# A change to a kernel

A Trainium2 kernel in raw Bass. Each change is traced through the code before it is run; then its result is given, and at the end why.

## The inputs

From the reference program:

~~~python
D_MODEL = 1024
BATCH = 1
SEQ = 256
DEPTH = 1
DEC_BATCH = 8
DEC_SEQ = 1
PAST_LEN = 2048
PAGE_SIZE = 128
N_META = 16
D_MIX = 2 * D_MODEL
D_SSM = D_MIX // 2
D_CONF = D_MIX - D_SSM
SSD_HEAD_DIM = 64
SSD_HEADS = D_SSM // SSD_HEAD_DIM
SSD_GROUPS = 2
SSD_STATE = 128
SSD_CONV = 4
SSD_CONV_DIM = D_SSM + 2 * SSD_GROUPS * SSD_STATE
CHUNK = 128
CONF_WIDTH = 31
N_EXPERTS = 32
TOP_K = 4
D_FF = D_MODEL
SWIGLU_LIMIT = 7.0
SWIGLU_ALPHA = 1.702
MOE_BLOCK = 128
EPS = 1e-5
D_IN_PROJ = D_SSM + SSD_CONV_DIM + SSD_HEADS + 2 * D_CONF
kernel_name = 'hymba_ssd_conformer_moe_step'
F32 = jnp.float32
~~~

The reference program's inputs, by name, type and shape:

~~~text
x_prompt: float32 [1, 256, 1024]
x_sample: float32 [8, 1, 1024]
state_ssm: float32 [1, 8, 16, 64, 128]
state_ssd_conv: float32 [1, 8, 3, 1536]
state_conf_conv: float32 [1, 8, 30, 1024]
meta_tokens: float32 [16, 1024]
g_mix: float32 [1, 1024]
w_in: float32 [1, 1024, 4624]
conv_ssd_w: float32 [1, 4, 1536]
conv_ssd_b: float32 [1, 1536]
dt_bias: float32 [1, 16]
a_log: float32 [1, 16]
d_skip: float32 [1, 16]
g_ssd_norm: float32 [1, 1024]
conv_conf_w: float32 [1, 31, 1024]
conv_conf_b: float32 [1, 1024]
ln_conf_g: float32 [1, 1024]
ln_conf_b: float32 [1, 1024]
w_out: float32 [1, 2048, 1024]
g_ffn: float32 [1, 1024]
w_router: float32 [1, 1024, 32]
b_router: float32 [1, 32]
w_gate: float32 [1, 32, 1024, 1024]
b_gate: float32 [1, 32, 1024]
w_up: float32 [1, 32, 1024, 1024]
b_up: float32 [1, 32, 1024]
w_down: float32 [1, 32, 1024, 1024]
b_down: float32 [1, 32, 1024]
g_final: float32 [1024]
~~~

## The kernel

This version passes the check below. Parts that the changes do not touch are left out, as marked.

~~~python
from contextlib import ExitStack
import concourse.bass as bass
from concourse import mybir
from concourse.alu_op_type import AluOpType as ALU
F32 = mybir.dt.float32
I32 = mybir.dt.int32
U32 = mybir.dt.uint32
ACT = mybir.ActivationFunctionType
AX = mybir.AxisListType.X
P = 128
D = 1024
KT = D // P
META, SEQ, NB = 16, 256, 8
TP = META + SEQ
T = TP + NB
TN = SEQ + NB
HEADS, HD, NST, GROUPS = 16, 64, 128, 2
HPG = HEADS // GROUPS
XBC = D + 2 * GROUPS * NST
XT_ = XBC // P
CW, SW = 31, 4
# ... lines 22 to 30 left out
X_TILE, Z_TILE, TILES = 2 * KT, 2 * KT + XT_, 3 * KT + XT_
NCH = TILES // 4
TILE_COLS = ([c + P * m for m in range(KT) for c in (COL_VAL, COL_GATE)] + [COL_X + P * m for m in range(XT_)]
             + [COL_Z + P * m for m in range(KT)])
VEC_PARTS = (("gmx", KT), ("gxb", XT_), ("gsn", KT), ("gcb", KT), ("glg", KT), ("glb", KT), ("gff", KT), ("gxw", SW * XT_),
             ("cw", KT * CW), ("wdt", KT * HEADS), ("wr", KT * NE), ("brt", NE), ("dtb", HEADS), ("aneg", HEADS), ("dsk", KT), ("gfi", KT))
# ... lines 37 to 40 left out
def build(nc, I, O):
    ctx = ExitStack()
    with ctx:
# ... lines 44 to 47 left out
        def view(t, off, *dims):
            n = 1
            for d in dims:
                n *= d
            a = t[:, off:off + n]
            if len(dims) == 1:
                return a
            names = "abc"[:len(dims)]
            return a.rearrange("p (" + " ".join(names) + ") -> p " + " ".join(names),
                               **dict(zip(names, dims)))
        def flat(ap):
            names = " ".join("abcd"[:len(ap.shape) - 1])
            return ap.rearrange(f"p {names} -> p ({names})")
        def bc(ap, axis, n):
            a = ap.unsqueeze(axis)
            s = list(a.shape)
            s[axis] = n
            return a.to_broadcast(s)
        PIECE = 2 * D
        NP = 12
        ring = sb("ring", NP * PIECE)
        extra = sb("extra", 4 * PIECE)
        acts = sb("acts", 16400)
        small = sb("small", 4000)
        ps = ctx.enter_context(nc.psum_tensor("ps", [P, 8, 512], F32))
        PAD = CW - 1 - META
        uT = view(acts, 0, KT, T)
        cbuf = view(acts, 2240, KT, PAD + TP)
        csmp = view(acts, 4528, KT, NB, CW)
        xa = view(acts, 6512, XT_, T)
        xsq = view(acts, 6512, KT, T)
        conv = view(acts, 9872, KT, TN)
        yT = view(acts, 11984, KT, TN)
        xT_in = view(acts, 14096, KT, T)
        accT = xT_in[:, :, META:T]
        ysq = view(acts, 0, KT, TN)
        csq = view(acts, 2240, KT, TN)
        zT = view(ring, 0, KT, TN)
# ... lines 86 to 91 stand in the diff
        dtx = view(ring, 5184, HEADS, HD)
        hT = view(ring, 6208, HEADS, HD)
        btok = view(ring, 7232, GROUPS, NST)
        hT2 = view(ring, 7616, HPG, HD)
        NST_IN = 4
        dtxb = [view(ring, 12288 + D * s, HEADS, HD) for s in range(NST_IN)]
        state = [view(ring, 8192 + D * s, HEADS, HD) for s in range(NST_IN)]
        so = [0]
        def sm(*dims):
            n = 1
            for d in dims:
                n *= d
# ... lines 104 to 106 left out
        ident, tri, tri_s, ones, mean_w = sm(P), sm(P), sm(P), sm(P), sm(P)
# ... lines 108 to 115 left out
        xw, cw = vec("gxw", SW, XT_), vec("cw", KT, CW)
# ... lines 117 to 120 left out
        acum = sm(2, HEADS)
# ... lines 122 to 125 left out
        xsmp, xsprod = sm(XT_, NB, SW), sm(XT_, NB, SW)
        xtail = sm(XT_, SW - 1 + NB)
# ... lines 128 to 133 left out
        cbm = flat(sgt)[:, 0:4 * P].rearrange("p (u t) -> p u t", u=4)
        dec_u = [dte[:, u, 0:HPG] for u in range(4)]
        cdec_u = [dtw[:, u, 0:HPG] for u in range(4)]
# ... lines 137 to 151 left out
        oe, ob, prior = view(acts, 1944, OVER), view(acts, 1968, OVER), view(acts, 1992, OVER)
        ole = view(acts, 2016, OVER, NE)
        SG = view(acts, D + 256, TN)
        S = view(acts, 9872, 3, CAP)
# ... lines 156 to 162 left out
        logit, top8 = view(acts, c0 + 204, 3, NE), view(acts, c0 + 300, 3, 8)
        topf, topw = view(acts, c0 + 324, 3, TOPK), view(acts, c0 + 336, 3, TOPK)
        eq, mask = view(acts, 4400, 3, TOPK, NE), view(acts, c0 + 476, 3, NE)
        tmp96 = view(acts, c0 + 572, 3, NE)
        cntf, nbo, cum = view(acts, c0 + 668, NE), view(acts, c0 + 700, NE), view(acts, c0 + 732, NE)
        oslot = view(acts, c0 + 1037, 3)
        topi = view(acts, c0 + 1040, 3, 8).bitcast(U32)
        zero32 = view(acts, c0 + 1073, NE)
        cnti = view(acts, c0 + 1111, NE + 2).bitcast(I32)
        rsum, nmax = view(acts, c0 + 1105, 3), view(acts, c0 + 1108, 3)
        yo = view(acts, 10928, KT, TN)
        fsq = view(acts, 6512, KT, TN)
# ... lines 175 to 181 stand in the diff
                 "xs_tr dtx_ready dtx_out sh_new sh_y sy_ready yg_ready ysq_ready yvar_mm yr_ready yn_ready "
                 "wo_y_landed wo_conf_landed wo_used wo_mm acc_ready h_tr hsq_ready hr_v hstd_ready xn_ready lg_mm nm_ready topexp "
                 "mask_ready gates_ready lgt_ready lt_mm pos_mm cnt_ready ht_done ht_ready xt_done xt_ready xg_out oh_ready "
                 "rows_zeroed rows_loaded xg_done sg_tr pick_done gp_ready sc_done gate_done g_ready hdn_ready "
                 "y_back p_ready acc_done s_ready rank_ready sg_ready sort_mm order_ready o_list sig_ready gate_used gate_half up_first piece_used o_tab f_ready f_out fsq_ready fss_mm frstd_ready iota_ready").split()
        ev = {n: sem(n) for n in names}
        landed = [sem(f"pair_landed{i}") for i in range(NP // 2)]
        win_landed = [sem(f"win_landed{i}") for i in range(5)]
        st_in = [sem(f"state_landed{s}") for s in range(NST_IN)]
        spread_in = [sem(f"spread_landed{s}") for s in range(NST_IN)]
        sh_out = [sem(f"state_out{s}") for s in range(NST_IN)]
        block = ctx.enter_context(nc.Block())
        WIN_BUF = (0, 1, 2, 3, 4, 0, 1, 2, 3)
        WIN_PLACE = ((extra, 0), (extra, 4096), (ring, 16384), (ring, 20480), (ring, 12288))
        def win(c):
            t, o = WIN_PLACE[WIN_BUF[c]]
            return view(t, o, KT, 512)
        def win_row(c):
            t, o = WIN_PLACE[WIN_BUF[c]]
# ... lines 201 to 207 stand in the diff
        def wout_row(q):
            return view(ring if q < 4 else extra, (16384 if q < 4 else 0) + (q % 4) * PIECE, PIECE)
        def piece(p):
            return view(ring, p * PIECE, 2, D)
        def pair_row(q):
            return view(ring, 2 * q * PIECE, 2 * PIECE)
        LAST_BANK = (6, 4, 2, 6)
        rowsum_d = nc.dram_tensor("row_sums", (2, HEADS, P), F32, kind="Internal").ap()
        dtx_d = nc.dram_tensor("dtx_rows", (NB, D), F32, kind="Internal").ap()
        expert_w = I["w_experts"]
        def expert_pair(e, q):
            return expert_w[bass.ds(e, 1), q].rearrange("o p n -> p (o n)")
        tok = [(0, P), (P, P), (2 * P, NB)]
        NR = CW - 1
        CONV_SETS = ((0, 1), (2, 3), (4, 5, 6, 7))
        ROUNDS = NR * len(CONV_SETS)
        UNIT_R = ((78, 79, 81), (81, 82, 84), (84, 85, 87), (87, 88, 90))
        @block.sync
        def _(sp):
            for h, e_ in enumerate(("x_lo", "x_hi")):
                sp.dma_start(flat(xT_in[:, 4 * h:4 * h + 4, :]), I["x_cm"][:, 4 * T * h:4 * T * (h + 1)]).then_inc(ev[e_], 16)
# ... lines 229 to 234 left out
            def load_state(b):
                sp.dma_start(flat(state[b % NST_IN]), I["state_t"][b]).then_inc(st_in[b % NST_IN], 16)
            load_win(0)
            sp.dma_start(flat(csmp), I["csmp_in"]).then_inc(ev["csmp_loaded"], 16)
            load_win(1)
            load_win(2)
            sp.dma_start(flat(xsmp), I["xsmp_in"]).then_inc(ev["xsmp_loaded"], 16)
            load_win(3)
            load_win(4)
            for c in range(5, NCH):
                sp.wait_ge(ev["win_done"], 4 * (c - 4))
                load_win(c)
                if c == 6:
                    sp.wait_ge(ev["rowsum_ready"], 1)
                    sp.dma_start(rowsum_d.rearrange("c h t -> h c t"), acT[0:HEADS]).then_inc(ev["rowsum_out"], 16)
                    sp.wait_ge(ev["rowsum_out"], 16)
                    sp.dma_start(view(ring, 8192, 4 * D), rowsum_d.rearrange("c h t -> (c h t)").partition_broadcast(P)
                                 ).then_inc(ev["rowsum_landed"], 16)
            sp.wait_ge(ev["win_done"], 4 * 6)
            load_wout(4, ev["wo_conf_landed"])
            load_wout(5, ev["wo_conf_landed"])
            sp.wait_ge(ev["win_done"], 4 * 7)
            load_wout(6, ev["wo_conf_landed"])
            load_wout(7, ev["wo_conf_landed"])
            sp.wait_ge(ev["win_done"], 4 * 8)
            load_wout(0, ev["wo_y_landed"])
            load_wout(1, ev["wo_y_landed"])
            sp.wait_ge(ev["win_done"], 4 * 9)
            load_wout(2, ev["wo_y_landed"])
            load_wout(3, ev["wo_y_landed"])
            def spread(b):
                sp.dma_start(flat(dtxb[b % NST_IN]), dtx_d[b].partition_broadcast(P)).then_inc(spread_in[b % NST_IN], 16)
# ... lines 267 to 270 left out
            sp.dma_start(O["ssm_p_t"], flat(hT)).then_inc(ev["hT_out"], 16)
            sp.wait_ge(ev["dtx_ready"], 1)
            sp.dma_start(dtx_d, flat(dtx[0:NB])).then_inc(ev["dtx_out"], 16)
# ... lines 274 to 276 left out
            for b in range(NB):
                sp.wait_ge(ev["sh_new"], b + 1)
                sp.dma_start(O["ssm_s_t"][b], flat(state[b % NST_IN])).then_inc(sh_out[b % NST_IN], 16)
# ... lines 280 to 324 left out
            for q in range(4):
                sp.wait_ge(ev["f_ready"], 2 * q + 2)
                sp.dma_start(O["y_t"][:, 2 * TN * q:2 * TN * (q + 1)], flat(yo[:, 2 * q:2 * q + 2, :])).then_inc(ev["f_out"], 16)
# ... lines 328 to 331 left out
        def _(g):
            for t, base, op in ((ident, 0, ALU.not_equal), (tri, 0, ALU.is_gt), (tri_s, 0, ALU.is_ge)):
# ... lines 334 to 337 left out
            for t, op in ((ident, ALU.not_equal), (tri, ALU.is_gt), (tri_s, ALU.is_ge)):
# ... lines 339 to 342 left out
            nc.gpsimd.memset(cbuf[:, :, 0:PAD], 0.0).then_inc(ev["consts"], 1)
# ... lines 344 to 355 left out
            for q in range(4):
                g.drain()
                nc.gpsimd.tensor_copy(eye4[32 * q:32 * q + NE, :], ident[32 * q:32 * q + NE, 32 * q:32 * q + NE])
# ... lines 359 to 365 left out
        def _(a):
            act = nc.scalar.activation
            a.dma_start(vecs, I["vecs"]).then_inc(ev["vec_loaded"], 16)
# ... lines 369 to 373 left out
            a.wait_ge(ev["x_lo"], 16)
            for m in range(4):
                act(xsq[:, m, :], xT_in[:, m, :], ACT.Square, scale=1.0 / 32).then_inc(ev["sq_a"], 1)
            a.wait_ge(ev["consts"], 1)
            a.wait_ge(ev["stat_mm"], 1)
            act(xrstd, ps[:, 6, 0:T], ACT.Ln, bias=eps_c)
            a.drain()
            act(xrstd, xrstd, ACT.Exp, scale=-0.5).then_inc(ev["xr_ready"], 1)
            tables(SIGMOID)
            a.wait_ge(ev["vec_loaded"], 16)
            def gate_out(m):
                a.wait_ge(ev["win_done"], 2 * m + 2)
                if m >= 2:
                    a.wait_ge(ev["glu_done"], m - 1)
                act(sgt[:, m % 2, :], ps[:, tile_bank(2 * m + 1), 0:T], ACT.Sigmoid).then_inc(ev["gsig_ready"], 1)
            def first_wide_tap(m):
                a.wait_ge(ev["glu_done"], m + 1)
                act(conv[:, m, 0:SEQ], cbuf[:, m, 0:SEQ], ACT.Identity, scale=cw[:, m, 0:1], bias=gcb[:, m:m + 1]
                    ).then_inc(ev["ctap_ready"], 1)
            gate_out(0)
            gate_out(1)
            first_wide_tap(0)
            first_wide_tap(1)
            tables(LN_EXP)
            a.wait_ge(ev["dt_v"], 1)
            act(dte, dta, ACT.Exp, scale=-1.0).then_inc(ev["dt_exp"], 1)
            act(aneg, aneg, ACT.Exp).then_inc(ev["dt_exp"], 1)
            a.wait_ge(ev["dt_v"], 2)
            act(dta, dtw, ACT.Ln).then_inc(ev["dt_exp"], 1)
            tables(SIGMOID)
            for m in range(2, KT):
# ... lines 405 to 413 stand in the diff
            act(dec[0:META, :], dec[0:META, :], ACT.Exp).then_inc(ev["meta_exp"], 1)
            decays(0)
            decays(1)
            a.dma_start(O["conf_s_t"], flat(csmp)).then_inc(ev["kept_out"], 16)
            a.dma_start(O["conf_p_t"], cbuf[:, :, PAD + TP - (CW - 1):PAD + TP]).then_inc(ev["kept_out"], 16)
            def narrow_first(x):
                b_ = tile_bank(X_TILE + x)
                a.wait_ge(ev["win_done"], X_TILE + x + 1)
                act(xtail[:, x, :], ps[:, b_, TP - (SW - 1):T], ACT.Copy)
                if x == 0:
                    a.wait_ge(ev["xsmp_loaded"], 16)
                act(xsmp[:, x, :, SW - 1], ps[:, b_, TP:T], ACT.Copy).then_inc(ev["xtail_out"], 1)
                act(xa[:, x, 0:TP], ps[:, b_, 0:TP], ACT.Identity, scale=xw[:, SW - 1, x:x + 1], bias=gxb[:, x:x + 1]
                    ).then_inc(ev["xtap_ready"], 1)
            def narrow_silu(x):
                a.wait_ge(ev["xconv_done"], x + 1)
                act(xa[:, x, 0:TP], xa[:, x, 0:TP], ACT.Silu).then_inc(ev["xa_ready"], 1)
# ... lines 431 to 436 stand in the diff
            a.wait_ge(ev["xtail_out"], XT_)
            a.dma_start(O["ssd_p_t"], flat(xtail)).then_inc(ev["kept_out"], 16)
            a.dma_start(O["ssd_s_t"], flat(xsmp)).then_inc(ev["kept_out"], 16)
            def z_tiles(first, last):
                for z in range(first, last):
                    a.wait_ge(ev["win_done"], Z_TILE + z + 1)
                    act(zT[:, z, :], ps[:, tile_bank(Z_TILE + z), 0:TN], ACT.Silu).then_inc(ev["z_out"], 1)
            a.wait_ge(ev["conv_done"], 1)
            z_tiles(0, 2)
            narrow_silu(XT_ - 2)
            narrow_silu(XT_ - 1)
            a.wait_ge(ev["xs_pre"], 1)
            act(xa[:, :, TP:T], xa[:, :, TP:T], ACT.Silu).then_inc(ev["xa_ready"], 1)
# ... lines 450 to 457 left out
            for h in range(2):
                a.wait_ge(ev["yg_ready"], h + 1)
                act(ysq[:, 4 * h:4 * h + 4, 0:SEQ], yT[:, 4 * h:4 * h + 4, 0:SEQ], ACT.Square, scale=1.0 / 32
                    ).then_inc(ev["ysq_ready"], 1)
            for h in range(2):
                a.wait_ge(ev["cent_ready"], h + 1)
                act(flat(csq[:, 4 * h:4 * h + 4, :]), flat(conv[:, 4 * h:4 * h + 4, :]), ACT.Square, scale=1.0 / 32
                    ).then_inc(ev["csq_ready"], 1)
            a.wait_ge(ev["yvar_mm"], 1)
            act(sgt[:, :, 0:SEQ], ps[:, 6, :].rearrange("p (g t) -> p g t", g=GROUPS), ACT.Ln, scale=2.0, bias=eps_c)
            a.drain()
            act(sgt[:, :, 0:SEQ], sgt[:, :, 0:SEQ], ACT.Exp, scale=-0.5).then_inc(ev["yr_ready"], 1)
            a.wait_ge(ev["var_mm"], 1)
            act(rstd3, ps[:, 1, 0:TN], ACT.Ln, bias=eps_c)
            a.drain()
            act(rstd3, rstd3, ACT.Exp, scale=-0.5).then_inc(ev["lr_ready"], 1)
            tables(SILU)
            for m in range(KT):
                a.wait_ge(ev["norm_ready"], m // 4 + 1)
                act(conv[:, m, :], conv[:, m, :], ACT.Silu, scale=glg[:, m:m + 1], bias=glb[:, m:m + 1]
# ... lines 478 to 480 left out
            act(ysq[:, :, SEQ:TN], yT[:, :, SEQ:TN], ACT.Square, scale=1.0 / 32).then_inc(ev["ysq_ready"], 1)
            a.wait_ge(ev["yvar_mm"], 2)
            act(sgt[:, :, SEQ:TN], ps[:, 7, 128:128 + 2 * NB].rearrange("p (g t) -> p g t", g=GROUPS), ACT.Ln, scale=2.0, bias=eps_c)
            a.drain()
            act(sgt[:, :, SEQ:TN], sgt[:, :, SEQ:TN], ACT.Exp, scale=-0.5).then_inc(ev["yr_ready"], 1)
            tables(SQRT)
            def token_major(m):
                a.wait_ge(ev["h_tr"], m + 1)
                act(xn[:, 0:2, P * m:P * (m + 1)], ps[:, 1 + m % 2, 0:2 * P].rearrange("p (j d) -> p j d", j=2), ACT.Copy)
                act(xn[0:NB, 2, P * m:P * (m + 1)], ps[0:NB, 1 + m % 2, 2 * P:3 * P], ACT.Copy).then_inc(ev["xn_ready"], 1)
            for m in range(KT):
                a.wait_ge(ev["acc_ready"], m + 1)
                act(hsq[:, m, :], accT[:, m, :], ACT.Square, scale=1.0 / 32).then_inc(ev["hsq_ready"], 1)
# ... lines 494 to 497 left out
            act(stat[:, 2, 0:2], ps[:, 3, 0:128].rearrange("p (j e) -> p j e", j=2)[:, :, NE], ACT.Sqrt, bias=eps_c)
            act(stat[0:NB, 2, 2:3], ps[0:NB, 3, 128 + NE:129 + NE], ACT.Sqrt, bias=eps_c[0:NB]).then_inc(ev["hstd_ready"], 1)
# ... lines 500 to 502 left out
            for j, (c, r) in enumerate(tok):
                act(topw[0:r, j, :], top8[0:r, j, 0:TOPK], ACT.Exp, bias=nmax[0:r, j:j + 1],
                    accum_out=rsum[0:r, j:j + 1])
                a.drain()
            act(stat[:, 3, 0:3], stat[:, 0, 0:3], ACT.Copy).then_inc(ev["topexp"], 1)
            tables(SIGMOID)
            def inputs_out(i2, b):
                a.wait_ge(ev["xg_done"], i2 + 1 + b)
                act(xg[:, 512 * b:512 * (b + 1)], ps[:, 4 + b, :], ACT.Copy).then_inc(ev["xg_out"], 1)
            def sigmoid(i2):
                for b in range(2):
                    a.wait_ge(ev["g_ready"], i2 + 1 + b)
                    act(sig[:, 512 * b:512 * (b + 1)], ge[:, 512 * b:512 * (b + 1)], ACT.Sigmoid, scale=ALPHA
                        ).then_inc(ev["sig_ready"], 1)
            def hidden_out(i2, b):
                a.wait_ge(ev["ht_done"], i2 + 1 + b)
                act(hT_e[:, 512 * b:512 * (b + 1)], ps[:, b, :], ACT.Copy).then_inc(ev["ht_ready"], 1)
            def output_out(n):
                a.wait_ge(ev["piece_used"], n * 8 + 8)
                for b in range(2):
                    act(ys[:, 512 * b:512 * (b + 1)], ps[:, 4 + b, :], ACT.Copy).then_inc(ev["y_back"], 1)
            def inputs_out_s(i2):
                a.wait_ge(ev["xg_done"], i2 + 2)
                act(xg[:, 0:256], ps[:, 4, 0:256], ACT.Copy).then_inc(ev["xg_out"], 2)
            def sigmoid_s(i2):
                a.wait_ge(ev["g_ready"], i2 + 2)
                act(sig[:, 0:256], ge[:, 0:256], ACT.Sigmoid, scale=ALPHA).then_inc(ev["sig_ready"], 2)
            def hidden_out_s(i2):
                a.wait_ge(ev["ht_done"], i2 + 2)
                act(hT_e[:, 0:256], ps[:, 0, 0:256], ACT.Copy).then_inc(ev["ht_ready"], 2)
            def output_out_s(n):
                a.wait_ge(ev["piece_used"], n * 8 + 8)
                act(ys[:, 0:256], ps[:, 4, 0:256], ACT.Copy).then_inc(ev["y_back"], 2)
            def gates_out(n):
                a.wait_ge(ev["pick_done"], n + 1)
                act(gp, ps[:, 7, 0:TN], ACT.Copy).then_inc(ev["gp_ready"], 1)
# ... lines 539 to 556 left out
            def final_squares(m):
                pair = (accT.rearrange("p (h m) t -> p m h t", h=2)[:, m], fsq.rearrange("p (h m) t -> p m h t", h=2)[:, m])
                act(pair[1], pair[0], ACT.Square, scale=1.0 / 32).then_inc(ev["fsq_ready"], 1)
# ... lines 560 to 574 left out
            act(frstd, ps[:, 0, 0:TN], ACT.Ln, bias=eps_c)
            a.drain()
            act(frstd, frstd, ACT.Exp, scale=-0.5).then_inc(ev["frstd_ready"], 1)
        @block.vector
        def _(v):
            V = nc.vector
            TT, TS, STT = V.tensor_tensor, V.tensor_scalar, V.scalar_tensor_tensor
            V.memset(dtt, 0.0)
            V.memset(dtd, 0.0)
            for b_ in (1, 3, 5):
                V.memset(ps[:, b_, :], 0.0)
            v.wait_ge(ev["x_hi"], 16)
            for m in range(4, KT):
                STT(xsq[:, m, :], xT_in[:, m, :], 1.0 / D, xT_in[:, m, :], ALU.mult, ALU.mult).then_inc(ev["sq_v"], 1)
            v.wait_ge(ev["vec_loaded"], 16)
            v.wait_ge(ev["xr_ready"], 1)
# ... lines 591 to 605 stand in the diff
                            ).then_inc(ev["tap_added"], 1)
            def glu(m):
                if m == 0:
                    v.wait_ge(ev["csmp_loaded"], 16)
                    v.wait_ge(ev["consts"], 1)
                v.wait_ge(ev["gsig_ready"], m + 1)
                val = ps[:, tile_bank(2 * m), :]
                TT(cbuf[:, m, PAD:PAD + TP], val[:, 0:TP], sgt[:, m % 2, 0:TP], ALU.mult)
                TT(csmp[:, m, :, CW - 1], val[:, TP:T], sgt[:, m % 2, TP:T], ALU.mult).then_inc(ev["glu_done"], 1)
            glu(0)
            glu(1)
            wide_conv(0, 4)
# ... lines 618 to 622 left out
            TT(dtt, dtt, bc(dtb, 1, 4), ALU.add)
# ... lines 624 to 649 left out
            STT(dta, dtt, -1.0, bc(aneg, 1, 4), ALU.mult, ALU.mult)
            TT(wr, wr, bc(gff, 2, NE), ALU.mult)
            v.drain()
            TT(decd[0:NB], bc(dta[0:NB, 2, :], 1, NB), bc(ident[0:NB, 0:NB], 2, HEADS), ALU.mult).then_inc(ev["dt_ready"], 1)
# ... lines 654 to 658 left out
            V.tensor_copy(acT[0:HEADS], ps[0:HEADS, 7, 192:448].rearrange("p (c t) -> p c t", c=2)).then_inc(ev["rowsum_ready"], 1)
            V.tensor_copy(acum, am[:, 0:2, :])
# ... lines 661 to 671 left out
            def exponents(u):
                c, g_ = u // 2, u % 2
                if u == 0:
                    v.wait_ge(ev["rowsum_landed"], 16)
                for k in range(HPG):
                    h = TS(Mh[u][:, k, :], Ce[u][:, k, :], acum[:, c, HPG * g_ + k:HPG * g_ + k + 1], 0.0, ALU.subtract, ALU.min)
                h.then_inc(ev["d_ready"], 1)
            exponents(0)
            exponents(1)
            v.drain()
            TT(cprod, csmp, bc(cw, 2, NB), ALU.mult)
            v.drain()
            V.tensor_reduce(conv[:, :, SEQ:TN], cprod, AX, ALU.add)
            v.drain()
            TT(conv[:, :, SEQ:TN], conv[:, :, SEQ:TN], bc(gcb, 2, NB), ALU.add).then_inc(ev["conv_done"], 1)
            def narrow_conv(x2, rounds):
                for s in range(1, SW):
                    for x in (x2, x2 + 1):
                        if s == 1:
                            v.wait_ge(ev["xtap_ready"], x + 1)
                        else:
                            v.wait_ge(ev["narrow_added"], 2 * x2 + 2 * (s - 2) + x - x2 + 1)
                        h = STT(xa[:, x, s:TP], ps[:, tile_bank(X_TILE + x), 0:TP - s], xw[:, SW - 1 - s, x:x + 1], xa[:, x, s:TP],
                                ALU.mult, ALU.add)
                        h.then_inc(ev["xconv_done" if s == SW - 1 else "narrow_added"], 1)
                    if s < SW - 1:
                        wide_conv(rounds[s - 1], rounds[s])
            wide_conv(49, 54)
            narrow_conv(0, (54, 56, 58))
            wide_conv(58, 60)
            narrow_conv(2, (60, 62, 63))
            narrow_conv(4, (63, 65, 66))
            narrow_conv(6, (66, 68, 69))
            narrow_conv(8, (69, 71, 72))
            narrow_conv(10, (72, 74, 75))
            v.wait_ge(ev["xtail_out"], XT_)
            TT(xsprod, xsmp, bc(xw.rearrange("p k m -> p m k"), 2, NB), ALU.mult)
            v.drain()
# ... lines 710 to 717 stand in the diff
                    TT(xdt[0:r, 8 * h:8 * h + 8, :], ps[0:r, 1 + h, :].rearrange("p (h d) -> p h d", h=HPG),
                       bc(dtt[0:r, g_, 8 * h:8 * h + 8], 2, HD), ALU.mult)
                V.tensor_copy(flat(btok[0:r]), ps[0:r, 5, 0:256]).then_inc(ev["xdt_ready"], 1)
# ... lines 721 to 729 stand in the diff
            rows_of_chunk(0, META, 3)
            v.wait_ge(ev["meta_exp"], 1)
            v.drain()
            TT(xdec[0:META], xdt[0:META], bc(dec[0:META, :], 2, HD), ALU.mult).then_inc(ev["hT_ready"], 1)
            v.wait_ge(ev["cb_mm"], 1)
            TT(cbm, ps[:, 4, :].rearrange("p (u t) -> p u t", u=4), bc(tri, 1, 4), ALU.mult)
            unit_factors(0)
            for g_ in range(GROUPS):
                v.wait_ge(ev["st_mm"], g_ + 1)
                V.tensor_copy(hT[:, 8 * g_:8 * g_ + 8, :], ps[:, 7 - g_, :].rearrange("p (h d) -> p h d", h=HPG)
                              ).then_inc(ev["hT_ready"], 1)
            rows_of_chunk(1, P, 0)
            unit_factors(1)
            wide_conv(76, 78)
            for u in range(4):
                c, g_ = u // 2, u % 2
                if u == 2:
                    rows_of_chunk(2, P, 1)
                v.drain()
                TT(xdec[:, 8 * g_:8 * g_ + 8, :], xdt[:, 8 * g_:8 * g_ + 8, :], bc(dec_u[u], 2, HD), ALU.mult
                   ).then_inc(ev["xdec_ready"], 1)
                TT(hT2, hT[:, 8 * g_:8 * g_ + 8, :], bc(cdec_u[u], 2, HD), ALU.mult).then_inc(ev["decay_done"], 1)
                wide_conv(UNIT_R[u][0], UNIT_R[u][1])
                if u < 2:
                    unit_factors(u + 2)
                v.wait_ge(ev["y_mm"], u + 1)
                for k in range(4):
                    m = 4 * g_ + k
                    h = STT(yT[:, m, c * P:(c + 1) * P], xa[:, m, META + c * P:META + (c + 1) * P], dsk[:, m:m + 1],
                            ps[:, 6 - 2 * g_, k * P:(k + 1) * P], ALU.mult, ALU.add)
                h.then_inc(ev["y_ready"], 1)
                v.wait_ge(ev["st_mm"], 3 + u)
                v.wait_ge(ev["decay_done"], u + 1)
                TT(hT[:, 8 * g_:8 * g_ + 8, :], hT2,
# ... lines 764 to 769 stand in the diff
                v.wait_ge(st_in[b % NST_IN], 16 * (b // NST_IN + 1))
                TT(s, s, bc(decb[:, b, :], 2, HD), ALU.mult)
                v.drain()
                v.wait_ge(spread_in[b % NST_IN], 16 * (b // NST_IN + 1))
                for g_ in range(GROUPS):
                    half = flat(s[:, 8 * g_:8 * g_ + 8, :])
                    h = STT(half, flat(dtxb[b % NST_IN][:, 8 * g_:8 * g_ + 8, :]), xa[:, KT + g_, TP + b:TP + b + 1], half, ALU.mult, ALU.add)
                h.then_inc(ev["sh_new"], 1)
            TT(sdt, xa[:, 0:KT, TP:T], bc(dsk, 2, NB), ALU.mult)
            v.wait_ge(ev["xs_tr"], 1)
            TT(dtx[0:NB], ps[0:NB, 1:3, :].rearrange("p a (h d) -> p (a h) d", d=HD), bc(dtt[0:NB, 2, :], 2, HD), ALU.mult
               ).then_inc(ev["dtx_ready"], 1)
            v.wait_ge(ev["z_out"], KT)
            v.drain()
            for h in range(2):
                TT(yT[:, 4 * h:4 * h + 4, 0:SEQ], yT[:, 4 * h:4 * h + 4, 0:SEQ], zT[:, 4 * h:4 * h + 4, 0:SEQ], ALU.mult
                   ).then_inc(ev["yg_ready"], 1)
            v.wait_ge(ev["mean_mm"], 1)
            for h in range(2):
                TT(conv[:, 4 * h:4 * h + 4, :], conv[:, 4 * h:4 * h + 4, :], bc(ps[:, 0, 0:TN], 1, 4), ALU.subtract
# ... lines 790 to 794 left out
            for h in range(2):
                TT(conv[:, 4 * h:4 * h + 4, :], conv[:, 4 * h:4 * h + 4, :], bc(rstd3, 1, 4), ALU.mult
                   ).then_inc(ev["norm_ready"], 1)
            for b in range(2, NB):
# ... lines 799 to 801 left out
                if b < 6:
                    for m in (2 * b - 4, 2 * b - 3):
                        STT(yT[:, m, 0:SEQ], yT[:, m, 0:SEQ], gsn[:, m:m + 1], sgt[:, m // 4, 0:SEQ], ALU.mult, ALU.mult)
            v.wait_ge(ev["sh_y"], NB)
            last = yT[:, :, SEQ:TN]
            TT(last, ps[:, 7, 0:KT * NB].rearrange("p (m b) -> p m b", m=KT), sdt, ALU.add).then_inc(ev["sy_ready"], 1)
            v.drain()
            TT(last, last, zT[:, :, SEQ:TN], ALU.mult).then_inc(ev["yg_ready"], 1)
            v.wait_ge(ev["yr_ready"], 2)
            TT(last.rearrange("p (g m) b -> p g m b", g=GROUPS), last.rearrange("p (g m) b -> p g m b", g=GROUPS),
               bc(sgt[:, :, SEQ:TN], 2, 4), ALU.mult)
            v.drain()
            TT(last, last, bc(gsn, 2, NB), ALU.mult).then_inc(ev["yn_ready"], 1)
# ... lines 815 to 845 left out
            TT(eq, bc(bc(iota_f[:, 0:NE], 1, TOPK), 1, 3), bc(topf, 3, NE), ALU.is_equal)
# ... lines 847 to 851 left out
            TT(topw, topw, bc(rsum, 2, TOPK), ALU.mult)
            v.drain()
            TT(eq, eq, bc(topw, 3, NE), ALU.mult)
# ... lines 855 to 907 left out
            def take_inputs(i2):
                for b in range(2):
                    v.wait_ge(ev["xt_done"], i2 + 1 + b)
                    TT(xT[:, 512 * b:512 * (b + 1)].rearrange("p (c h s) -> p c h s", c=4, h=2),
                       ps[:, 2 + b, :].rearrange("p (c h s) -> p c h s", c=4, h=2),
                       bc(gff.rearrange("p (h c) -> p c h", h=2), 3, HALF), ALU.mult).then_inc(ev["xt_ready"], 1)
            def take_inputs_s(i2):
                v.wait_ge(ev["xt_done"], i2 + 2)
                TT(xT[:, 0:256].rearrange("p (c q s) -> p c q s", c=2, q=4),
                   ps[:, 2, 0:256].rearrange("p (c q s) -> p c q s", c=2, q=4),
                   bc(gff.rearrange("p (q c) -> p c q", q=4), 3, QUAR), ALU.mult).then_inc(ev["xt_ready"], 2)
# ... lines 919 to 1008 left out
            with v.If(n_over > 0):
                TT(ole, bc(cum, 1, OVER), bc(iota_f[:, 0:OVER], 2, NE), ALU.is_le)
# ... lines 1011 to 1013 left out
                TT(ole, ole, bc(nbo, 1, OVER), ALU.mult)
# ... lines 1015 to 1017 left out
                TT(ole, bc(iota_f[:, 0:NE], 1, OVER), bc(oe, 2, NE), ALU.is_equal)
                v.drain()
                TT(ole, ole, bc(capr, 1, OVER), ALU.mult)
# ... lines 1021 to 1056 left out
        def _(pe):
            MM = nc.tensor.matmul
            def TR(out, in_):
                r = in_.shape[0]
                return nc.tensor.transpose(out, in_, ident[0:r, 0:r])
            pe.wait_ge(ev["consts"], 1)
            for m in (0, 4, 1, 5, 2, 6, 3, 7):
                pe.wait_ge(ev[("sq_a", "sq_v")[m // 4]], m % 4 + 1)
                h = MM(ps[:, 6, 0:T], ones, xsq[:, m, :], start=(m == 0), stop=(m == 7))
            h.then_inc(ev["stat_mm"], 1)
            def w_in_tiles(first, last):
                for j in range(first, last):
                    c, q = j // 4, j % 4
# ... lines 1070 to 1076 stand in the diff
                    elif j >= 6:
                        pe.wait_ge(ev["glu_done"], (j - 6) // 2 + 1)
                    lo = META if j >= Z_TILE else 0
                    for k in range(KT):
                        if j == 0:
                            pe.wait_ge(ev["uT_ready"], k + 1)
                        h = MM(ps[:, tile_bank(j), 0:T - lo], win(c)[:, k, P * q:P * (q + 1)], uT[:, k, lo:T],
                               start=(k == 0), stop=(k == KT - 1))
                    h.then_inc(ev["win_done"], 1)
            w_in_tiles(0, 4)
            for g_, (c, r) in enumerate(((META, P), (META + P, P), (TP, NB), (0, META))):
                for k in range(KT):
# ... lines 1089 to 1093 left out
            for c in range(2):
                MM(ps[:, 7, HEADS * c:HEADS * (c + 1)], tri, dta[:, c, :], start=True, stop=True)
            MM(ps[0:META, 7, 32:48], tri[0:META, 0:META], dta[0:META, 3, :], start=True, stop=True)
            MM(ps[0:META, 7, 48:64], ones[0:META, 0:META], dta[0:META, 3, :], start=True, stop=True)
            for c in range(2):
                MM(ps[0:HEADS, 7, 192 + P * c:192 + P * (c + 1)], dta[:, c, :], tri, start=True, stop=True)
            MM(ps[:, 7, 64:64 + NB * HEADS], ones[0:NB, :], flat(decd[0:NB]), start=True, stop=True).then_inc(ev["acum_mm"], 1)
            w_in_tiles(9, Z_TILE)
            def chunk_rows(n, c, r):
                pe.wait_ge(ev["xa_ready"], XT_)
                if n:
                    pe.wait_ge(ev["xdt_ready"], n)
                for m in range(KT):
                    TR(ps[0:r, 1 + m // 4, P * (m % 4):P * (m % 4 + 1)], xa[:, m, c:c + r])
                for g_ in range(GROUPS):
                    h = TR(ps[0:r, 5, P * g_:P * (g_ + 1)], xa[:, KT + g_, c:c + r])
                h.then_inc(ev["xtok_mm"], 1)
            def unit(u):
# ... lines 1112 to 1114 left out
                pe.wait_ge(ev["m_ready"], u + 1)
                pe.wait_ge(ev["hT_ready"], 4 + g_ if c else 3)
                if c:
                    pe.wait_ge(ev["y_ready"], u - 1)
                for k in range(0, HPG, 2):
                    half = [ps[64 * i_:64 * (i_ + 1), bank, P * (k // 2):P * (k // 2 + 1)] for i_ in range(2)]
                    for i_ in range(2):
                        MM(half[i_], xdt[:, 8 * g_ + k + i_, :], Mh[u][:, k + i_, :], start=True, stop=False, skip_group_check=True)
                    for i_ in range(2):
                        h = MM(half[i_], hT[:, 8 * g_ + k + i_, :], Ce[u][:, k + i_, :], start=False, stop=True, skip_group_check=True)
                h.then_inc(ev["y_mm"], 1)
                pe.wait_ge(ev["xdec_ready"], u + 1)
# ... lines 1127 to 1132 stand in the diff
            for u in range(4):
                c, g_ = u // 2, u % 2
                cs = META + c * P
                h = MM(ps[:, 4, P * u:P * (u + 1)], xa[:, KT + g_, cs:cs + P], xa[:, KT + 2 + g_, cs:cs + P], start=True, stop=True)
            h.then_inc(ev["cb_mm"], 1)
            w_in_tiles(Z_TILE + 3, Z_TILE + 4)
            pe.wait_ge(ev["xdt_ready"], 1)
            pe.wait_ge(ev["hT_ready"], 1)
            for g_ in range(GROUPS):
                MM(ps[:, 7 - g_, :], btok[0:META, g_, :], xdec[0:META, 8 * g_:8 * g_ + 8, :].rearrange("p h d -> p (h d)"),
# ... lines 1143 to 1155 stand in the diff
                for m in range(KT):
                    h = MM(ps[:, 7, NB * m + b:NB * m + b + 1], state[b % NST_IN][:, 2 * m:2 * m + 2, :].rearrange("p h d -> p (h d)"),
                           xa[:, KT + 2 + m // 4, TP + b:TP + b + 1], start=True, stop=True)
                h.then_inc(ev["sh_y"], 1)
            def conf_tiles(first, last):
                for m in range(first, last):
                    for k in range(KT):
                        if m == 0:
                            pe.wait_ge(ev["conf_ready"], k + 1)
                        h = MM(ps[:, m, 0:TN], wout(4 + k // 2)[:, k % 2, P * m:P * (m + 1)], conv[:, k, :],
                               start=(k == 0), stop=False, skip_group_check=True)
                return h
            pe.wait_ge(ev["xa_ready"], XT_ + 1)
            for m in range(KT):
                h = TR(ps[0:NB, 1 + m // 4, P * (m % 4):P * (m % 4 + 1)], xa[:, m, TP:T])
            h.then_inc(ev["xs_tr"], 1)
            pe.wait_ge(ev["z_out"], KT)
            pe.wait_ge(ev["conv_done"], 2)
            for m in range(KT):
                h = MM(ps[:, 0, 0:TN], mean_w, conv[:, m, :], start=(m == 0), stop=(m == KT - 1))
            h.then_inc(ev["mean_mm"], 1)
            for g_ in range(GROUPS):
                pe.wait_ge(ev["ysq_ready"], g_ + 1)
                for m in range(4):
                    h = MM(ps[:, 6, SEQ * g_:SEQ * (g_ + 1)], ones, ysq[:, 4 * g_ + m, 0:SEQ], start=(m == 0), stop=(m == 3))
# ... lines 1181 to 1196 left out
            for g_ in range(GROUPS):
                for m in range(4):
                    h = MM(ps[:, 7, 128 + NB * g_:128 + NB * (g_ + 1)], ones, ysq[:, 4 * g_ + m, SEQ:TN], start=(m == 0), stop=(m == 3))
# ... lines 1200 to 1206 left out
            def route_sums(m):
                pe.wait_ge(ev["hsq_ready"], m + 1)
                MM(ps[0:NE, 0, 0:TN], wr[:, m, :], accT[:, m, :], start=(m == 0), stop=(m == KT - 1), skip_group_check=True)
                return MM(ps[NE:2 * NE, 0, 0:TN], ones[:, 0:NE], hsq[:, m, :], start=(m == 0), stop=(m == KT - 1), skip_group_check=True)
# ... lines 1211 to 1216 left out
            for m in range(KT):
                for k in range(KT):
                    h = MM(ps[:, m, 0:TN], wout(k // 2)[:, k % 2, P * m:P * (m + 1)], yT[:, k, :],
                           start=False, stop=(k == KT - 1), skip_group_check=True)
# ... lines 1221 to 1257 left out
            def bias(bank, row):
                for h_, dst in enumerate(halves(bank)):
                    MM(dst, oh[row:row + NE, :], brow[row:row + NE, 512 * h_:512 * (h_ + 1)],
                       start=True, stop=False, skip_group_check=True)
            def piece_products(p, b, src, bank, fresh, i16):
                pe.wait_ge(landed[p // 2], i16)
                hs = []
                for k in range(2):
                    kk = 2 * (p % 4) + k
                    o = 512 * b + P * (kk % 4) + HALF * (kk // 4)
                    for h_, dst in enumerate(halves(bank + b)):
                        hs.append(MM(dst, src[:, o:o + HALF], piece(p)[:, k, 512 * h_:512 * (h_ + 1)],
                                     start=(fresh and kk == 0), stop=(kk == KT - 1), skip_group_check=True))
# ... lines 1271 to 1293 left out
            def bias_s(bank, row):
                for q, dst in enumerate(quarters(bank)):
                    MM(dst, oh[row:row + NE, 0:QUAR], brow[row:row + NE, 256 * q:256 * (q + 1)],
                       start=False, stop=False, skip_group_check=True)
            def piece_products_s(p, src, bank, fresh, i16):
                pe.wait_ge(landed[p // 2], i16)
                hs = []
                for k in range(2):
                    kk = 2 * (p % 4) + k
                    o = P * (kk % 2) + QUAR * (kk // 2)
                    for q, dst in enumerate(quarters(bank)):
                        hs.append(MM(dst, src[:, o:o + QUAR], piece(p)[:, k, 256 * q:256 * (q + 1)],
                                     start=(fresh and kk == 0), stop=(kk == KT - 1), skip_group_check=True))
# ... lines 1307 to 1335 left out
            for j, (c, r) in enumerate(tok):
                TR(ps[0:NE, 6, c:c + r], slotp[0:r, j, 1:NE + 1])
                MM(ps[32:32 + NE, 6, c:c + r], gates[0:r, j, 1:NE + 1], ident[0:r, 0:r], start=True, stop=True)
                for q in range(4):
                    h = MM(ps[QUAR * q:QUAR * q + NE, 7, c:c + r], gates[0:r, j, 1:NE + 1], ident[0:r, 0:r], start=True, stop=True)
            h.then_inc(ev["sg_tr"], 1)
            first = pe.value_load(cnti[0:1, 1:2], min_val=0, max_val=TN)
# ... lines 1343 to 1355 left out
            by_width(first, first_inputs)
# ... lines 1357 to 1373 left out
            def up_of(n, i16):
# ... lines 1375 to 1381 left out
                else:
                    bias(1, 64)
                    bias(3, 96)
# ... lines 1385 to 1437 left out
            def big_expert(i, count, then=None):
                pe.wait_ge(ev["oh_ready"], i + 1)
                pe.wait_ge(ev["xt_ready"], i * 2 + 2)
                bias(0, 64)
                bias(2, 96)
# ... lines 1443 to 1482 left out
            big_expert(0, first, find_order)
            small_expert(1, first, count_of(3))
# ... lines 1485 to 1501 left out
            with pe.If(n_over > 0):
                with pe.Fori(0, OVER) as j:
                    with pe.If(j < n_over):
# ... lines 1505 to 1509 left out
                        bias(0, 64)
                        bias(2, 96)
# ... lines 1512 to 1527 left out
_OUTS = {"y_t": (P, KT * TN), "ssm_p_t": (P, D), "ssd_p_t": (P, XT_ * (SW - 1 + NB)),
         "conf_p_t": (P, KT, CW - 1), "ssm_s_t": (NB, P, D), "ssd_s_t": (P, XT_ * NB * SW), "conf_s_t": (P, KT * NB * CW)}
# ... lines 1530 to 1532 left out
def kernel(**inputs):
# ... lines 1534 to 1543 left out
    vec = {"gmx": _channels(x["g_mix"][0]), "gxb": _channels(x["conv_ssd_b"][0]), "gsn": _channels(x["g_ssd_norm"][0]),
           "gcb": _channels(x["conv_conf_b"][0]), "glg": _channels(x["ln_conf_g"][0]), "glb": _channels(x["ln_conf_b"][0]),
           "gff": _channels(x["g_ffn"][0]), "gxw": _channels(x["conv_ssd_w"][0]).transpose(0, 2, 1),
           "cw": _channels(x["conv_conf_w"][0]), "wdt": w_in[:, COL_DT:COL_DT + HEADS].reshape(KT, P, HEADS).transpose(1, 0, 2),
# ... lines 1548 to 1572 left out
    y_p, y_s = y[None, 0:SEQ], y[SEQ:TN, None]
    ssm_p = got["ssm_p_t"].reshape(P, HEADS, HD).transpose(1, 2, 0)[None, None]
    ssd_p = got["ssd_p_t"].reshape(P, XT_, SW - 1 + NB)[:, :, 0:SW - 1].transpose(2, 1, 0).reshape(1, 1, SW - 1, XBC)
    conf_p = got["conf_p_t"].transpose(2, 1, 0).reshape(1, 1, CW - 1, D)
    ssm_s = got["ssm_s_t"].reshape(NB, P, HEADS, HD).transpose(0, 2, 3, 1)[None]
    ssd_s = got["ssd_s_t"].reshape(P, XT_, NB, SW)[..., 1:].transpose(2, 3, 1, 0).reshape(1, NB, SW - 1, XBC)
    conf_s = got["conf_s_t"].reshape(P, KT, NB, CW)[..., 1:].transpose(2, 3, 1, 0).reshape(1, NB, CW - 1, D)
    return tuple(_np.ascontiguousarray(a) for a in (y_p, y_s, ssm_p, ssd_p, conf_p, ssm_s, ssd_s, conf_s))
~~~

## The check

Each version is built for the chip and then run in the instruction-level simulator with its race detector on. The run must end, and the outputs must be finite and agree with the reference within bounds. A version can fail by a data race, a semaphore race, a deadlock, NaN or inf, wrong values, a read of memory that it has not written, or a refusal by the build. The simulator fills memory that was never written with NaN and refuses most reads of bytes that still belong to an earlier tile.

## Change 1, to the kernel above

~~~diff
--- before.py
+++ after.py
@@ -86,6 +86,8 @@
         cprod = view(ring, 0, KT, NB, CW)
         acT = view(ring, 2112, 2, P)
         Mh = [view(ring, at, HPG, P) for at in (2112, 3136, 12288, 13312)]
+        PE_TILE, PE_TAP, PE_TAPS = KT - 1, CW - 16, 16
+        diag = view(ring, 14336, PE_TAPS, P)
         Ce = [view(ring, 8192 + D * u, HPG, P) for u in range(4)]
         xdt = view(ring, 4160, HEADS, HD)
         xdec = view(ring, 5184, HEADS, HD)
@@ -175,7 +177,7 @@
         frstd = view(acts, 9872, TN)
         hsq = view(acts, 2240, KT, TN)
         lgT = view(acts, 5016, TN)
-        names = ("rowsum_ready rowsum_out rowsum_landed tap_added narrow_added decay_done consts x_lo x_hi vec_loaded sq_a sq_v stat_mm xr_ready uT_ready win_done gsig_ready glu_done csmp_loaded xsmp_loaded "
+        names = ("diag_ready taps_mm rowsum_ready rowsum_out rowsum_landed tap_added narrow_added decay_done consts x_lo x_hi vec_loaded sq_a sq_v stat_mm xr_ready uT_ready win_done gsig_ready glu_done csmp_loaded xsmp_loaded "
                  "dt_mm dt_v dt_exp dt_ready ctap_ready conv_done xtap_ready xtail_out xconv_done xs_pre xa_ready z_out "
                  "acum_mm meta_v meta_exp decb_ready xtok_mm xdt_ready cb_mm acb_mm d_ready e_ready ce_ready m_ready xdec_ready "
                  "y_mm st_mm y_ready hT_ready hT_out kept_out mean_mm cent_ready csq_ready var_mm lr_ready norm_ready conf_ready "
@@ -201,7 +203,7 @@
             return view(t, o, KT * 512)
         def tile_bank(j):
             if j >= Z_TILE:
-                return 4 + j - Z_TILE if j < Z_TILE + 2 else 3 * (j % 2)
+                return (4, 5, 0, 3, 0, 0, 0, 0)[j - Z_TILE]
             return j % 6
         def wout(q):
             return view(ring if q < 4 else extra, (16384 if q < 4 else 0) + (q % 4) * PIECE, 2, D)
@@ -405,9 +407,18 @@
                 gate_out(m)
                 first_wide_tap(m)
             def decays(u):
-                a.wait_ge(ev["d_ready"], u + 1)
-                act(flat(Mh[u]), flat(Mh[u]), ACT.Exp).then_inc(ev["e_ready"], 1)
-                act(flat(Ce[u]), flat(Ce[u]), ACT.Exp).then_inc(ev["ce_ready"], 1)
+                if u < 2:
+                    a.wait_ge(ev["d_ready"], u + 1)
+                    act(flat(Mh[u]), flat(Mh[u]), ACT.Exp)
+                else:
+                    for k in range(HPG):
+                        act(Mh[u][:, k, :], Ce[u][:, k, :], ACT.Relu, scale=-1.0, bias=acum[:, u // 2, HPG * (u % 2) + k:HPG * (u % 2) + k + 1])
+                    a.drain()
+                    act(flat(Mh[u]), flat(Mh[u]), ACT.Exp, scale=-1.0)
+                act(flat(Ce[u]), flat(Ce[u]), ACT.Exp)
+                a.drain()
+                act(dec_u[u], Mh[u][:, :, P - 1], ACT.Copy)
+                act(cdec_u[u], Ce[u][:, :, P - 1], ACT.Copy).then_inc(ev["ce_ready"], 1)
             tables(EXP)
             a.wait_ge(ev["meta_v"], 1)
             act(flat(decb), ps[:, 7, 64:64 + NB * HEADS], ACT.Exp).then_inc(ev["decb_ready"], 1)
@@ -431,6 +442,9 @@
             tables(SILU)
             for x in range(XT_):
                 narrow_first(x)
+                if x >= XT_ - PE_TAPS // 2:
+                    for j in (2 * (x - XT_) + PE_TAPS, 2 * (x - XT_) + PE_TAPS + 1):
+                        act(diag[:, j, :], ident, ACT.Identity, scale=cw[:, PE_TILE, PE_TAP + j:PE_TAP + j + 1]).then_inc(ev["diag_ready"], 1)
                 if x >= 3 and x % 2:
                     narrow_silu(x - 3)
                     narrow_silu(x - 2)
@@ -591,15 +605,17 @@
             for m in range(KT):
                 STT(uT[:, m, :], xT_in[:, m, :], gmx[:, m:m + 1], xrstd, ALU.mult, ALU.mult).then_inc(ev["uT_ready"], 1)
             tap_no = {}
+            def on_pe(m, k):
+                return m == PE_TILE and k >= PE_TAP
             for q_ in range(ROUNDS):
-                for m_ in CONV_SETS[q_ // NR]:
+                for m_ in [t for t in CONV_SETS[q_ // NR] if not on_pe(t, 1 + q_ % NR)]:
                     tap_no[m_, 1 + q_ % NR] = len(tap_no) + 1
             def wide_conv(first, last):
                 for q in range(first, last):
                     tiles, k = CONV_SETS[q // NR], 1 + q % NR
                     if k == 1:
                         v.wait_ge(ev["ctap_ready"], tiles[-1] + 1)
-                    for m in tiles:
+                    for m in [t for t in tiles if not on_pe(t, k)]:
                         if k > 1:
                             v.wait_ge(ev["tap_added"], tap_no[m, k - 1])
                         STT(conv[:, m, 0:SEQ], cbuf[:, m, k:k + SEQ], cw[:, m, k:k + 1], conv[:, m, 0:SEQ], ALU.mult, ALU.add
@@ -710,8 +726,6 @@
             V.tensor_reduce(xa[:, :, TP:T], xsprod, AX, ALU.add)
             v.drain()
             TT(xa[:, :, TP:T], xa[:, :, TP:T], bc(gxb, 2, NB), ALU.add).then_inc(ev["xs_pre"], 1)
-            exponents(2)
-            exponents(3)
             def rows_of_chunk(n, r, g_):
                 v.wait_ge(ev["xtok_mm"], n + 1)
                 for h in range(2):
@@ -721,9 +735,6 @@
             def unit_factors(u):
                 c, g_ = u // 2, u % 2
                 v.wait_ge(ev["ce_ready"], u + 1)
-                V.tensor_copy(dec_u[u], Mh[u][:, :, P - 1])
-                V.tensor_copy(cdec_u[u], Ce[u][:, :, P - 1])
-                v.drain()
                 TT(Mh[u], Mh[u], bc(cbm[:, u, :], 1, HPG), ALU.mult)
                 TT(Ce[u], Ce[u], bc(xa[:, 10 + g_, 16 + c * P:16 + (c + 1) * P], 1, HPG), ALU.mult).then_inc(ev["m_ready"], 1)
             wide_conv(75, 76)
@@ -764,6 +775,9 @@
                    ps[:, 7, :].rearrange("p (h d) -> p h d", h=HPG), ALU.add).then_inc(ev["hT_ready"], 1)
                 wide_conv(UNIT_R[u][1], UNIT_R[u][2])
             wide_conv(UNIT_R[3][2], ROUNDS)
+            v.wait_ge(ev["taps_mm"], 1)
+            v.wait_ge(ev["tap_added"], tap_no[PE_TILE, PE_TAP - 1])
+            TT(conv[:, PE_TILE, 0:SEQ], conv[:, PE_TILE, 0:SEQ], ps[:, 3, 0:SEQ], ALU.add)
             v.drain().then_inc(ev["conv_done"], 1)
             def decode(b):
                 s = state[b % NST_IN]
@@ -1070,7 +1084,7 @@
                     if q == 0:
                         pe.wait_ge(win_landed[WIN_BUF[c]], 16 * (c // 5 + 1))
                     if j >= Z_TILE + 4:
-                        pe.wait_ge(ev["z_out"], j - Z_TILE - 1)
+                        pe.wait_ge(ev["z_out"], 3 if j == Z_TILE + 4 else j - Z_TILE)
                     elif j >= X_TILE + 6:
                         x = j - 6 - X_TILE if j < Z_TILE else (6, 7, 8, 11)[j - Z_TILE]
                         pe.wait_ge(ev["xconv_done"], x + 1)
@@ -1127,6 +1141,14 @@
                 pe.wait_ge(ev["hT_ready"], 3 + u)
                 MM(ps[:, 7, :], btok[:, g_, :], xdec[:, 8 * g_:8 * g_ + 8, :].rearrange("p h d -> p (h d)"),
                    start=True, stop=True).then_inc(ev["st_mm"], 1)
+            def pe_taps(first, last):
+                if first == 0:
+                    pe.wait_ge(ev["z_out"], 4)
+                    pe.wait_ge(ev["diag_ready"], PE_TAPS)
+                for j in range(first, last):
+                    h = MM(ps[:, 3, 0:SEQ], diag[:, j, :], cbuf[:, PE_TILE, PE_TAP + j:PE_TAP + j + SEQ],
+                           start=(j == 0), stop=(j == PE_TAPS - 1), skip_group_check=True)
+                return h
             w_in_tiles(Z_TILE, Z_TILE + 3)
             pe.wait_ge(ev["z_out"], 2)
             chunk_rows(0, 0, META)
@@ -1143,13 +1165,17 @@
                    start=True, stop=True).then_inc(ev["st_mm"], 1)
             chunk_rows(1, META, P)
             w_in_tiles(Z_TILE + 4, Z_TILE + 5)
+            pe_taps(0, 5)
             unit(0)
             chunk_rows(2, META + P, P)
             w_in_tiles(Z_TILE + 5, Z_TILE + 6)
+            pe_taps(5, 9)
             unit(1)
             w_in_tiles(Z_TILE + 6, Z_TILE + 7)
+            pe_taps(9, 13)
             unit(2)
             w_in_tiles(Z_TILE + 7, Z_TILE + 8)
+            pe_taps(13, PE_TAPS).then_inc(ev["taps_mm"], 1)
             unit(3)
             def sample_y(b):
                 pe.wait_ge(ev["sh_new"], b + 1)
~~~

### Trace

1. The hunks, in order.
 - `diag` is added: 16×128 = 2048 columns of `ring` from 14336.
 - Semaphores `diag_ready` and `taps_mm` are added.
 - `tile_bank` moves Z tiles 5 and 7 from bank 3 to bank 0.
 - `decays` on ScalarE drops `e_ready`, makes units 2 and 3 itself from `Ce` and `acum`, and writes `dec_u`, `cdec_u`.
 - Sixteen `diag` writes join the narrow loop.
 - `wide_conv` and `tap_no` skip tile 7, taps 15 to 30.
 - `exponents(2)`, `exponents(3)` and the copies plus drain in `unit_factors` go.
 - VectorE adds bank 3 into `conv[:, 7]` before the second `conv_done`.
 - The Z wait becomes 3, then `j - Z_TILE`.
 - `pe_taps` is added in four pieces (5, 4, 4, 3).

2. Who else owns ring 14336..16383? `Mh[3]` ends at 13312+1024 = 14336, so it abuts. `WIN_PLACE[4]` is ring 12288..16383, and `WIN_BUF` names buffer 4 only for c=4, tiles 16..19. The first `diag` write is at x=4, after `narrow_first(4)` waits `win_done` ≥ 16+4+1 = 21. Tile 19 gives the twentieth increment, so PE has finished that window and its load has landed. `wout` starts at 16384. The front of `diag` is free.

3. `dtxb[2]` and `dtxb[3]` cover 14336..16383 too. Can a spread land while PE reads `diag`? The spread reads `dtx_d`, filled by the DMA that waits `dtx_ready`. VectorE increments `dtx_ready` below `v.wait_ge(ev["taps_mm"], 1)` in its queue, so every tap matmul precedes the fill. The exact spread waits are left out, but a spread that ran before the fill would already have read unwritten `dtx_d` in the passing code. Ordered.

4. `diag` indices. x=4 gives j = 2·(4−12)+16 = 0 and 1; x=7 gives 6, 7; x=11 gives 14, 15. That is 16 increments, matching `diag_ready` ≥ 16. Each write is `ident` times `cw[:, 7, 15+j]`, so row p carries its weight on column p. `lhsT.T @ rhs` is then a per-channel scaling. ScalarE waited `vec_loaded` and `consts` earlier, the same `consts` count that PE takes before using `ident`. A per-partition scale pointer is legal on ACTIVATE.

5. Tap reads. `cbuf` is 14+272 = 286 wide. j=0 reads 15..270, j=15 reads 30..285, in bounds and beyond the zero pad. VectorE's formula for tap k reads `cbuf[:, m, k:k + SEQ]`, the same shift with k=15+j. Who orders `cbuf[7]` for PE? ScalarE waited `glu_done` ≥ 8 in `first_wide_tap(7)`, before any `diag_ready` increment. Later overwrites by `csq` come after `cent_ready`, which VectorE issues after `taps_mm`. Closed at both ends.

6. Bank 3. Z tile 3 is its last Z user now; `pe.wait_ge(ev["z_out"], 4)` says ScalarE has read it. X tiles in bank 3 are x=5 and x=11; Z tile 3 itself waits `xconv_done` ≥ 12. Units use banks 6, 4 and 7, transposes 1, 2 and 5. `conf_tiles` reaches bank 3 only after `conf_ready`, downstream of the second `conv_done`. `start` is on j=0 only, all 128 output partitions and 256 columns. The Trainium skill on PSUM says `first_mm` clears bits only in its own bank, so starts by units between the pieces leave the partial sum intact. VectorE reads after `taps_mm`, carried by the last matmul; matmuls complete in program order.

7. Bank 0. Z tiles 2, 4, 5, 6, 7 use it in turn. Tile 4 waits `z_out` ≥ 3 (tile 2 read); tile 5 waits 5 (tile 4 read); tile 6 waits 6; tile 7 waits 7. Each wait covers exactly the previous occupant. No overwrite.

8. Do the tighter waits close a cycle? PE before `unit(0)` needs `z_out` ≥ 4 and `diag_ready` 16. ScalarE finishes `diag` in its narrow loop; tile 3 is produced before `pe_taps`. `decays(2)` and `decays(3)` now wait for nothing. The placement of the remaining `z_tiles` and those decays is in left-out lines; printed ScalarE waits ahead of them (`conv_done` 1, `xs_pre`) rest on VectorE work before the units. For VectorE, `taps_mm` precedes `unit(3)` on PE, and u=3 already waits `st_mm` 6 from that unit. No cycle is visible.

9. New exponents. Old: exp(min(Ce − acum, 0)). New: Relu(−Ce + acum), then Exp with scale −1. Since min(a,0) = −relu(−a), these agree. u=2 uses `acum[:, 1, 0..7]`, u=3 `acum[:, 1, 8..15]`, the old indices. `Ce` is exponentiated only after the Relu reads: a drain stands between Relu and both in-place Exps.

10. Does ScalarE see `Ce[2]` landed and `acum` written? It waited `d_ready` ≥ 2 in `decays(1)`. VectorE increments that after `rowsum_landed` ≥ 16 and after `tensor_copy(acum, ...)`. Both follow transitively. Writing `Mh[2]` at 12288 also falls in window 4, covered by the `win_done` waits in step 2.

11. `dec_u` and `cdec_u` lie in `dte` and `dtw`. VectorE's softplus use of them precedes the `d_ready` increments. ScalarE drains after the Exps, copies column 127, and `ce_ready` rides on the last copy. `unit_factors(u)` waits u+1 before multiplying `Mh[u]` in place and before `xdec` reads `dec_u[u]`. So the copy reads unmultiplied values.

12. Could a removed increment starve a wait? `e_ready` and the third and fourth `d_ready` have no printed waiter besides the old `decays`. Left-out lines may hold one; none is shown.

13. Convolution counts. Rounds 0..59 are unchanged. In set (4,5,6,7), k=1..14 keeps four tiles and k=15..30 keeps three: 224 entries. Both loops filter with the same test, so numbering matches issue order. Tile 7's last lookup in the loop is k=14 reading key 13. The final wait uses `tap_no[7, 14]`, which exists. The closing TT has one PSUM input and one SBUF input, legal, and `v.drain()` precedes `conv_done`.

14. Weighing: the riskiest new access is PE's accumulation in bank 3 read by VectorE, closed by `taps_mm` and the `z_out` ≥ 4 wait; next is `diag` against `dtxb`, closed by `dtx_ready` after `taps_mm`. The remaining doubt is a left-out waiter on `e_ready` or `d_ready`. The forecast is a pass.

Verdict before the run: it passes the check (chance of passing: 88 in 100).

### Result

The version failed with a data race.

~~~text
RaceCondition: Single-core race (core 0)
READ(small) without proper synchronization with prior op WRITE(small) which is DVE instruction #303, but this READ is only synchronized with DVE instructions through #301.
Prior Instruction I-1381 : DVE TensorTensor wait:S[cb_mm]>=1 out=[dt.float32@small_set+1844:[[4000, 128], [1, 512]]] in=[dt.float32@ps_set+2048:[[4096, 128], [1, 512]], dt.float32@small_set+128:[[4000, 128], [0, 4], [1, 128]]] op=AluOpType.mult 
Current Instruction I-1383 : DVE TensorTensor wait:S[ce_ready]>=1 out=[dt.float32@ring_set+2112:[[24576, 128], [1, 1024]]] in=[dt.float32@ring_set+2112:[[24576, 128], [1, 1024]], dt.float32@small_set+1844:[[4000, 128], [0, 8], [1, 128]]] op=AluOpType.mult 
~~~

## Trying a fix

The prior instruction, I-1381, is VectorE's `TT(cbm, ...)` after the `cb_mm` wait: it is DVE #303 and writes 512 columns at small 1844. The current one, I-1383, waits `ce_ready` >= 1, works in place on ring 2112, which is `Mh[0]`, and reads 128 columns at small 1844, which is `cbm[:, 0, :]`. It is ordered only through #301. The removed `v.drain()` in `unit_factors` stood between them; the copies moved to ScalarE, but the drain also published `cbm`. `ce_ready` comes from ScalarE and does not follow this product. A repair needs a same-engine completion point after the write of `cbm`. One drain there serves all four units, so `unit_factors` need not regain one. The other printed pairs hold: `hT2` waits `decay_done`, `xdec` and `hT` have the drain in the unit loop, and `xdt` is refilled through PE.

~~~diff
--- before.py
+++ after.py
@@ -745,4 +745,5 @@
             v.wait_ge(ev["cb_mm"], 1)
             TT(cbm, ps[:, 4, :].rearrange("p (u t) -> p u t", u=4), bc(tri, 1, 4), ALU.mult)
+            v.drain()
             unit_factors(0)
             for g_ in range(GROUPS):
~~~

The drain completes the whole `cbm` write before `unit_factors(0)` reads its first quarter, and the later units read the same finished tile. It waits on no other engine, so it adds no cycle, and it changes no semaphore count or space. The `dec_u` and `cdec_u` copies stay on ScalarE, published by `ce_ready`. What remains is a second fault behind this one, in the tap accumulation, the left-out order of the Z tiles, or a left-out waiter on `e_ready`. A pass is likely. Chance of passing: 86 in 100.

The patched version passed the check.

The run confirms that the drain orders the `cbm` write before its first read and that nothing else in change 1 trips the check; the patched version was not run on a chip. It cures the fault and keeps the whole change. One drain returns before unit 0, and it waits for all earlier VectorE work, not `cbm` alone. A drain before the `Mh[u]` product would also serve, at each of four calls.

## Why change 1 failed

The deciding rule is the message's: program order on VectorE does not by itself order a read after a write. The Trainium skill on the Vector engine agrees that a same-engine read-after-write needs a semaphore or the like. Its measured stale cases are a `[P,1]` statistic used as a scalar operand and the tail of the written tile; this read takes the head, so harm on a chip is unsettled.

The trace in hindsight. Step 1 recorded that "the copies plus drain in `unit_factors` go", but no later step asked what that drain ordered. Step 11 came nearest: it closed the call with "`unit_factors(u)` waits u+1 before multiplying `Mh[u]` in place", checking `Mh` and `dec_u` but never the other operand, `cbm`. The weighing in step 14 then put the remaining doubt on waiters for `e_ready` or `d_ready`, which is not what failed.

Step 13's 224 entries are right only as the whole of `tap_no`: set (4, 5, 6, 7) gives 14·4 + 16·3 = 104, and the first 60 rounds give 120.

To carry over. For a read-after-write fault like this one: when a change deletes a drain on VectorE, list every earlier VectorE write that the drain covered, including those made by the caller, and find what now orders each one before its next VectorE read.
